# A change to a kernel

A Trainium2 kernel in raw Bass. Each change is traced through the code before it is run; then its result is given, and at the end why.

## The inputs

From the reference program:

~~~python
D_MODEL = 1024
BATCH = 1
SEQ = 1024
DEPTH = 1
N_MIXERS = 2
MLSTM_HEADS = 4
MLSTM_DK = 128
MLSTM_DV = D_MODEL // MLSTM_HEADS
MLSTM_CHUNK = 128
QK_WIDTH = MLSTM_HEADS * MLSTM_DK
V_WIDTH = MLSTM_HEADS * MLSTM_DV
N_GATE_COLS = 4 * MLSTM_HEADS
MLSTM_IN_WIDTH = 2 * QK_WIDTH + 2 * V_WIDTH + N_GATE_COLS
FORGET_BIAS = 3.0
POOL_WINDOWS = (2, 4, 8, 16)
POOL_GROUPS = len(POOL_WINDOWS)
POOL_GROUP_WIDTH = D_MODEL // POOL_GROUPS
D_FF = 4 * D_MODEL
PLE_DIM = 256
N_MLSTM_LAYERS = (DEPTH + N_MIXERS - 1) // N_MIXERS
N_POOL_LAYERS = DEPTH // N_MIXERS
EPS = 1e-6
RWKV_HEADS = 8
RWKV_HEAD_DIM = 64
RWKV_WIDTH = RWKV_HEADS * RWKV_HEAD_DIM
DECAY_LORA = 64
ICLR_LORA = 64
GN_EPS = 64e-5
ATT_HEADS = 8
ATT_HEAD_DIM = 64
ATT_WIDTH = ATT_HEADS * ATT_HEAD_DIM
KV_LATENT = 128
IDX_HEADS = 8
IDX_HEAD_DIM = 64
TOPK_MAX = 256
Q_BLOCK = 128
NUM_BUCKETS = 32
MAX_DISTANCE = 128
NORM_EPS = 1e-6
N_SHIFT = 3 * RWKV_WIDTH + DECAY_LORA + ICLR_LORA
N_IN = sum(COL_SIZES)
def setup_inputs(seed=0):
    out = dict(first_inputs(seed))
    for name, value in second_inputs(seed + 1).items():
        if name != "x":
            out[name + "_2"] = value
    return out
def setup_inputs(seed=0):
    import zlib
    import numpy as np
    out = dict(_drawn_inputs(seed))
    spreads = {}
    factors = {'norm_ple': 8.0,
     'ple_gate_b': 8.0,
     'ada_b_2': 5.023,
     'norm_g_2': 4.541,
     'w2_2': 5.173,
     'a0_2': 2.76,
     'k_k_2': 74.681,
     'k_a_2': 3.061,
     'lnx_g_2': 58.431,
     'lnx_b_2': 200.0,
     'kv_norm_g_2': 8.0,
     'w_uk_2': 4.048,
     'rel_bias_2': 23.42}
    for name, (base, spread) in spreads.items():
        noise = np.random.default_rng([zlib.crc32(name.encode()), seed]).standard_normal(out[name].shape)
        drawn = base * np.exp(spread * noise) if base else spread * noise
        out[name] = __import__('jax').numpy.asarray(drawn.astype(out[name].dtype))
    for name, factor in factors.items():
        out[name] = (out[name] * factor).astype(out[name].dtype)
    return out
~~~

## The kernel

This version passes the check below. Parts that the changes do not touch are left out, as marked.

~~~python
import numpy as np
import concourse.bass as bass
from concourse import mybir
from concourse.alu_op_type import AluOpType as ALU
F32 = mybir.dt.float32
F32R = mybir.dt.float32r
ACT = mybir.ActivationFunctionType
AX = mybir.AxisListType.X
P = 128
T = 1024
D = 1024
HALF = 512
# ... lines 13 to 20 left out
SLOTS = 4
# ... lines 22 to 110 left out
class Stream:
    def __init__(self, nc, m, name):
# ... lines 113 to 115 left out
        self.hi_ready = S(f"{name}_weights_hi")
        self.lo_ready = S(f"{name}_weights_lo")
# ... lines 118 to 120 left out
    def loads(self, sp, weights, units, others=None):
# ... lines 122 to 128 left out
        with sp.Fori(1, units // 2) as i:
            for s in range(2):
                sp.wait_ge(self.lo_ready, i * 2 + (s - 1))
                load(i * 2 + s, s)
        if units % 2:
            sp.wait_ge(self.lo_ready, units - 2)
            load(units - 1, 0)
    def hi(self, act, n, s):
        act.wait_ge(self.loaded[s], (n - s) * 8 + 16)
        act.wait_ge(self.products, n * 2)
        self.nc.scalar.copy(self.m.w_hi[:, s, :], self.m.w_raw[:, s, :]).then_inc(self.hi_ready, 1)
    def his(self, act, units):
        act.wait_ge(self.loaded[0], 16)
        self.nc.scalar.copy(self.m.w_hi[:, 0, :], self.m.w_raw[:, 0, :]).then_inc(self.hi_ready, 1)
# ... lines 143 to 147 left out
    def los(self, pool, units):
        m = self.m
        def lo(n, s):
            pool.wait_ge(self.hi_ready, n + 1)
            self.nc.gpsimd.tensor_tensor(m.w_lo[:, s, :], m.w_raw[:, s, :], m.w_hi[:, s, :].bitcast(F32),
                                         ALU.subtract).then_inc(self.lo_ready, 1)
# ... lines 154 to 167 left out
    def multiply(self, pe, units, hi, lo):
        def unit(n, s):
            pe.wait_ge(self.lo_ready, n + 1)
# ... lines 171 to 179 left out
    def drain(self, eng, hf, units, take, credit=2, per_unit=None):
# ... lines 181 to 190 left out
    st = Stream(nc, m, name)
# ... lines 192 to 218 left out
class Units:
    def __init__(self, nc, m, name, halves):
        S = new_semaphore(nc)
        self.nc, self.m, self.units = nc, m, len(halves)
        self.upto = [sum(halves[:n + 1]) for n in range(len(halves))]
        self.loaded = [S(f"{name}_loaded{q}") for q in range(SLOTS)]
        self.hi_ready, self.lo_ready = S(f"{name}_hi_ready"), S(f"{name}_lo_ready")
        self.products = S(f"{name}_half_products")
    def load(self, sp, n, weights):
        if n >= SLOTS:
            sp.wait_ge(self.products, self.upto[n - SLOTS])
        sp.dma_start(self.m.raw4[:, n % SLOTS, :], weights).then_inc(self.loaded[n % SLOTS], 16)
    def hi(self, act, n):
        act.wait_ge(self.loaded[n % SLOTS], 16 * (n // SLOTS + 1))
        self.nc.scalar.copy(self.m.hi4[:, n % SLOTS, :], self.m.raw4[:, n % SLOTS, :]).then_inc(self.hi_ready, 1)
    def lo(self, pool, n):
        pool.wait_ge(self.hi_ready, n + 1)
        self.nc.gpsimd.tensor_tensor(self.m.lo4[:, n % SLOTS, :], self.m.raw4[:, n % SLOTS, :],
                                     self.m.hi4[:, n % SLOTS, :].bitcast(F32), ALU.subtract).then_inc(self.lo_ready, 1)
    def tile_product(self, n, k, bank, hf, hi, lo):
        m, nc, s = self.m, self.nc, n % SLOTS
        w, out = slice(k * P, (k + 1) * P), m.ps[:, bank, :]
        nc.tensor.matmul(out, m.hi4[:, s, w], m.rounded(hi + k, half(hf)), start=(k == 0), stop=False)
        nc.tensor.matmul(out, m.hi4[:, s, w], m.rounded(lo + k, half(hf)), start=False, stop=False)
        return nc.tensor.matmul(out, m.lo4[:, s, w], m.rounded(hi + k, half(hf)), start=False, stop=(k == KT - 1))
    def half_product_at(self, pe, n, bank, hi_at, lo_at, ready=None):
        m, nc, s = self.m, self.nc, n % SLOTS
        out = m.ps[:, bank, :]
        pe.wait_ge(self.lo_ready, n + 1)
        for k in range(KT):
# ... lines 249 to 251 left out
            nc.tensor.matmul(out, m.hi4[:, s, w], hi_at(k), start=(k == 0), stop=False)
            nc.tensor.matmul(out, m.hi4[:, s, w], lo_at(k), start=False, stop=False)
            last = nc.tensor.matmul(out, m.lo4[:, s, w], hi_at(k), start=False, stop=(k == KT - 1))
        last.then_inc(self.products, 1)
    def half_product(self, pe, n, bank, hf, hi, lo, taken, before, ready=None):
        pe.wait_ge(self.lo_ready, n + 1)
# ... lines 258 to 286 left out
def mlstm_front(nc, m):
    S = new_semaphore(nc)
    earlier = len(IN_USE)
    st = Units(nc, m, "in", [2] * FRONT)
# ... lines 291 to 329 left out
    with nc.Block() as block:
        @block.sync
        def _(sp):
# ... lines 333 to 341 left out
            for n in range(2, FRONT):
# ... lines 343 to 349 left out
                elif n == 6:
# ... lines 351 to 356 left out
                elif n == 8:
# ... lines 358 to 365 left out
                elif n == 10:
# ... lines 367 to 373 left out
                elif n == 13:
                    sp.wait_ge(max_ready, 1)
                    sp.dma_start(m.d["scan_rows"][0], mx).then_inc(rows_stored, 16)
                elif n == 15:
# ... lines 378 to 387 left out
        def _(pe):
# ... lines 389 to 413 left out
            pe.wait_ge(st.lo_ready, 2)
# ... lines 415 to 519 left out
        def _(dve):
            step = Steps(dve, dstep)
            def rest_of_x(k):
                dve.wait_ge(x_hi, k + 1)
                dve.wait_ge(x_squared, k + 1)
                nc.vector.scalar_tensor_tensor(m.rounded(XR + k), m.chunk(XR + k), m.par("norm_mix", k),
                                               m.rounded(XF + k).bitcast(F32), ALU.mult, ALU.subtract).then_inc(x_lo, 1)
# ... lines 527 to 552 left out
            for n in range(1, FRONT):
# ... lines 554 to 563 left out
                if n == 3:
# ... lines 565 to 567 left out
                    step.done(nc.vector.scalar_tensor_tensor(lf, frow, 0.0, e1, ALU.min, ALU.subtract))
                    for rs, ts, _ in dirs:
                        step.done(nc.vector.tensor_tensor_scan(b[rs, ts], lf[rs, ts], zero[rs], 0.0, ALU.add, ALU.add))
                    step.done(nc.vector.tensor_tensor(g, irow, b, ALU.subtract))
# ... lines 572 to 603 left out
def mlstm_scan(nc, m):
    units = SCAN_UNITS
# ... lines 606 to 639 left out
    with nc.Block() as block:
        @block.sync
        def _(sp):
            for u in range(2, n_units + 2):
# ... lines 644 to 652 left out
                if n >= 0 and n % 2 == 0 and n < 2 * SLOTS:
# ... lines 654 to 816 left out
class Mlp:
# ... lines 818 to 828 left out
    def lo(self, f, i, o):
        return self.m.rounded(*quarter((OP_DOWN if f % 2 else OP_UP)[i], o))
# ... lines 831 to 834 left out
    def ring_hi(self, s):
        j = s % RING
        return self.m.hi4[:, j, 0:HALF] if j < SLOTS else self.m.rounded(RING_HIGH + j - SLOTS, half(0))
    def ring_lo(self, s):
        j = s % RING
        return self.m.hi4[:, j, HALF:2 * HALF] if j < SLOTS else self.m.rounded(RING_HIGH + j - SLOTS, half(1))
    def ring_raw(self, s):
        j = s % RING
        return self.m.wbuf[:, SLOTS + j, HALF:2 * HALF] if j < SLOTS else self.m.chunk(RING_HIGH + j - SLOTS, half(1))
    def a11(self, o):
        return self.m.raw4[:, o, 0:HALF]
    def a12(self, o):
        return self.m.raw4[:, o, HALF:2 * HALF]
# ... lines 848 to 886 left out
    hi, lo = {(0, 0): (B11, B21), (1, 0): (T2, OP_HI[0]), (1, 1): (T1, T3), (0, 1): (T4, B22)}[k // 4, hf]
# ... lines 888 to 891 left out
def rest_of_gate_input(nc, m, dve, k):
    dve.wait_ge(m.o_hi, k + 1)
    nc.vector.scalar_tensor_tensor(m.rounded(ORAW + k), m.chunk(ORAW + k), m.par("norm_mix", k),
                                   m.rounded(OX + k).bitcast(F32), ALU.mult, ALU.subtract).then_inc(m.o_lo, 1)
# ... lines 896 to 914 left out
def block_one_tail(nc, m):
    S = new_semaphore(nc)
    W0, P0, A0 = KT, 2 * KT, 4 * KT
    NA = 10
    st = m.tail
    J_W, J_P, J_A = 2 * W0, 2 * P0, 2 * P0 + 2 * KT
# ... lines 921 to 973 left out
    def source(n):
        if n < W0:
            return m.d["w_in"][FRONT + n]
        if n < P0:
            return m.d["w_out"][n - W0]
        if n < A0:
            return m.d["w_pgate"][(n - P0) % KT]
        return m.d["w_att"][ATT_ORDER[(n - A0) % NA]]
    with nc.Block() as block:
        @block.sync
        def _(sp):
# ... lines 985 to 993 left out
            def after_attention_unit(i):
# ... lines 995 to 1001 left out
                elif i == 2:
                    store_residual(0)
                elif i == 8:
                    sp.wait_ge(bias_copied, 1)
                    sp.dma_start(m.d["bias_rows"], brow).then_inc(bias_stored, 16)
                elif i == 10:
# ... lines 1008 to 1010 left out
                elif i == 12:
# ... lines 1012 to 1016 left out
                elif i == 11:
                    store_residual(1)
                elif i == 13:
                    sp.wait_ge(taken, J_A + NA + 2)
                    for q in range(2):
                        sp.dma_start(m.chunk(KD, rows=slice(64 * q, 64 * q + 64)), m.chunk(KW, rows=slice(0, 64))).then_inc(kd_loaded, 16)
            def load_top(f, o):
                if f == 0:
                    sp.wait_ge(st.products, st.upto[P0 - SLOTS + o])
# ... lines 1026 to 1029 left out
                sp.dma_start(m.raw4[:, o, :], m.d["w_mlp"][KT * f + o]).then_inc(mlp.top_loaded[o], 16)
# ... lines 1031 to 1078 left out
            for n in range(SLOTS, st.units):
                st.load(sp, n, source(n))
                if n == W0 + SLOTS - 1:
# ... lines 1082 to 1084 left out
                if n == P0 - 1:
                    feed_mlp()
                if n == P0 + SLOTS - 1:
# ... lines 1088 to 1092 left out
                after_attention_unit(n - SLOTS - A0)
# ... lines 1094 to 1097 left out
        def _(pe):
# ... lines 1099 to 1135 left out
            pe.wait_ge(st.lo_ready, 2)
# ... lines 1137 to 1146 left out
            for n in range(W0, P0):
                full(n, GH_T, GL_T, gated_ready if n == W0 else None)
            def wait_bank(f, i, o):
                t = taken_before(f)
                if f % 2 == 0:
# ... lines 1152 to 1156 left out
                    elif i == P2:
# ... lines 1158 to 1162 left out
                    elif i in (P5, P6):
                        pe.wait_ge(mlp.taken, t + o + 1)
                    elif i in (P7, P3):
# ... lines 1166 to 1168 left out
                else:
                    if i == P1:
                        pe.wait_ge(mlp.taken, t - PAIRS + o + 1)
                    elif i == P2:
# ... lines 1173 to 1176 left out
            def wait_operand(f, i, k):
                if is_split(f):
                    pe.wait_ge(mlp.op_lo, mlp.op_lo_0 + PAIRS * split_before(f, i) + k + 1)
                elif k == 0:
# ... lines 1181 to 1257 left out
            for i in range(2 * KT):
                hf, u = divmod(i, KT)
                n, j = P0 + i, J_P + i
# ... lines 1261 to 1269 left out
                elif i >= 6:
# ... lines 1271 to 1277 left out
            def absorbed(hf, h):
# ... lines 1279 to 1282 left out
                if h == 0:
                    pe.wait_ge(taken, J_A + NA * hf + 6)
# ... lines 1285 to 1288 left out
            def after_unit(i):
                hf, u = divmod(i, NA)
# ... lines 1291 to 1293 left out
                if u == 3:
                    pe.wait_ge(taken, J_A + NA * hf + 2)
# ... lines 1296 to 1300 left out
                if NA <= i < NA + 4:
                    for h in (2 * (i - NA), 2 * (i - NA) + 1):
                        absorbed(0, h)
                if i >= 2 * NA - 4:
                    for h in (2 * (i - 2 * NA + 4), 2 * (i - 2 * NA + 4) + 1):
                        absorbed(1, h)
            for i in range(2 * NA):
                hf, u = divmod(i, NA)
                n, j = A0 + i, J_A + i
# ... lines 1310 to 1315 left out
        def _(act):
# ... lines 1317 to 1325 left out
            def weights_hi(s):
# ... lines 1327 to 1329 left out
                elif s < SLOTS:
                    act.wait_ge(st.products, st.upto[P0 - SLOTS + s])
# ... lines 1332 to 1335 left out
                elif i == P4:
# ... lines 1337 to 1340 left out
            def operand_hi(t):
# ... lines 1342 to 1349 left out
                elif o == 0 and b:
# ... lines 1351 to 1356 left out
                elif i in (P1, P2, P3):
# ... lines 1358 to 1370 left out
            def keep_bank(f, i, o):
# ... lines 1372 to 1376 left out
                elif i == P5:
# ... lines 1378 to 1385 left out
            def second_input(e):
# ... lines 1387 to 1391 left out
                elif e < 8:
                    act.wait_ge(mlp.products, PER_PHASE * LAST + PAIRS * (P5 + 1))
                elif e >= 12:
                    act.wait_ge(mlp.products, PER_PHASE * LAST + PAIRS * (P6 + 1))
                nc.scalar.mul(m.rounded(*n2_place(k, hf)[0]), x, m.par("norm_ple", k)).then_inc(n2_hi, 1)
            def second_square(e):
# ... lines 1398 to 1400 left out
                elif e - 4 in (1, 2, 3):
                    act.wait_ge(x2_added, e - 4)
                elif e > 8:
# ... lines 1404 to 1441 left out
            for n in range(W0, P0):
                if n + 2 < P0:
                    st.hi(act, n + 2)
                else:
                    weights_hi(n + 2 - P0)
                for hf in range(2):
                    if n == P0 - 1 and hf:
# ... lines 1449 to 1459 left out
            for s in range(MP):
# ... lines 1461 to 1484 left out
                if s in (MP - 3, MP - 2):
                    st.hi(act, P0 + s - (MP - 3))
# ... lines 1487 to 1516 left out
            st.hi(act, P0 + 2)
            st.hi(act, P0 + 3)
# ... lines 1519 to 1522 left out
            for i in range(2 * KT):
                if i != 1:
                    st.hi(act, P0 + max(i + 3, 4))
# ... lines 1526 to 1537 left out
            for i in range(2 * NA):
                if A0 + i + 3 < st.units:
                    st.hi(act, A0 + i + 3)
# ... lines 1541 to 1547 left out
                hf, u = divmod(i, NA)
                if u == 1:
                    act.wait_ge(taken, J_A + NA * hf + 1)
                    act.wait_ge(s1_added, 2 * KT - 2)
                    nc.scalar.activation(ckv_r[hf], m.chunk(CKV, half(hf)), ACT.Square).then_inc(ckv_squared, 1)
                if u == 4:
                    root(ckv_r[hf], ckv_var, hf + 1, ckv_rooted)
                if i == 8:
                    act.wait_ge(bias_ready, 1)
                    nc.scalar.copy(brow, m.ps[0:AH, 5, 0:NDIST]).then_inc(bias_copied, 1)
                if NA <= i < NA + 4:
                    take_absorbed(0, 2 * (i - NA))
                if i >= 2 * NA - 4:
                    take_absorbed(1, 2 * (i - 2 * NA + 4))
        @block.gpsimd
        def _(pool):
            def add_square(j, before, squared, added):
                k, hf = divmod(j - before, 2)
                if k:
                    pool.wait_ge(squared, 2 * k + hf + 1)
                    nc.gpsimd.tensor_tensor(S1[hf], S1[hf], sq[hf], ALU.add).then_inc(added, 1)
            def weights_lo(s):
                f, i, o = where(s)
                if rest_by_pool(s):
                    pool.wait_ge(mlp.w_hi, mlp.w_hi_0 + s + 1)
                    nc.gpsimd.tensor_tensor(mlp.ring_lo(s), mlp.weights_raw(s), mlp.ring_hi(s).bitcast(F32), ALU.subtract
                                            ).then_inc(mlp.w_lo[1], 1)
            def add_second_square(e):
                k, hf = X2_ORDER[e]
                if e not in (0, 4):
                    pool.wait_ge(x2_squared, e + 1)
                    if e > 1:
                        pool.wait_ge(x2_added, e - 1 if e < 5 else e - 2)
                    nc.gpsimd.tensor_tensor(S1[hf], S1[hf], sq4[e % 4], ALU.add).then_inc(x2_added, 1)
            def rest_of_heads(f):
                for hf in range(2):
                    pool.wait_ge(g_hi, 2 * f + hf + 1)
                    nc.gpsimd.tensor_tensor(m.rounded(GL_T + f, half(hf)), m.chunk(GL_T + f, half(hf)),
                                            m.rounded(GH_T + f, half(hf)).bitcast(F32), ALU.subtract).then_inc(g_lo, 1)
            for n in range(W0):
                st.lo(pool, n + 2)
                for f in T_AFTER.get(n - 1, ()):
                    if f < LO_LAST:
                        rest_of_heads(f)
            for n in range(W0, P0):
                if n + 2 < P0:
                    st.lo(pool, n + 2)
                k = n - W0
                for hf in range(2):
                    if k >= 2:
                        pool.wait_ge(x_added, 2 * k + hf - 3)
                    add_square(2 * n + hf, J_W, x_squared, x_added)
            for s in range(MP):
                if s + HI_LEAD < MP:
                    weights_lo(s + HI_LEAD)
                if s >= 3:
                    f, i, o = where(s - 3)
                    if f == LAST and i in (P2, P7, P3, P4):
                        add_second_square(PAIRS * (P2, P7, P3, P4).index(i) + o)
                if s in (MP - 3, MP - 2):
                    st.lo(pool, P0 + s - (MP - 3))
            add_second_square(2 * KT - 3)
            add_second_square(2 * KT - 2)
            add_second_square(2 * KT - 1)
            def add_square_of_second_half(i):
                u = i - KT
                if u > 0:
                    pool.wait_ge(x3_squared, 2 * i + 1)
                    pool.wait_ge(s1_added, KT - 1 + u - 1)
                    nc.gpsimd.tensor_tensor(S1[1], S1[1], sq[0], ALU.add).then_inc(s1_added, 1)
            def add_gained(i):
                hf, u = divmod(i, KT)
                add_square_of_second_half(i)
                if u:
                    pool.wait_ge(x3_squared, 2 * i + 2)
                    if u > 1:
                        pool.wait_ge(s2_added, (KT - 1) * hf + u - 1)
                    nc.gpsimd.tensor_tensor(S2[hf], S2[hf], sq[1], ALU.add).then_inc(s2_added, 1)
            for i in range(2 * KT):
                if i == 2:
                    pool.wait_ge(p_hi, 2)
                    nc.gpsimd.tensor_tensor(m.rounded(PR, n=2), m.chunk(PR, n=2), m.rounded(PHI, n=2).bitcast(F32),
                                            ALU.subtract).then_inc(p_lo, 1)
# ... lines 1631 to 1647 stand in the diff
                k, hf = X2_REST_ORDER[r]
                hi, lo = n2_place(k, hf)
                dve.wait_ge(n2_hi, X2_ORDER.index((k, hf)) + 1)
                dve.wait_ge(mlp.products, PER_PHASE * LAST + PAIRS * ((P2, P7, P3, P4)[r // 4] + 1))
                nc.vector.scalar_tensor_tensor(m.rounded(*lo), m.chunk(TX + k, half(hf)), m.par("norm_ple", k),
                                               m.rounded(*hi).bitcast(F32), ALU.mult, ALU.subtract).then_inc(n2_lo, 1)
            def sum_inputs(k):
                def tile(c):
                    return m.chunk(*quarter(c, k % 4))
                dve.wait_ge(mlp.x_made, mlp.x_made_0 + 2 * k + 2)
                if k < 4:
                    nc.vector.tensor_tensor(tile(T1), tile(T3), tile(B11), ALU.subtract).then_inc(mlp.x_summed, 1)
                else:
                    dve.wait_ge(mlp.x_summed, k - 3)
                    nc.vector.tensor_tensor(tile(T3), tile(B22), tile(T3), ALU.subtract).then_inc(mlp.x_summed, 1)
                    nc.vector.tensor_tensor(tile(T2), tile(B22), tile(T1), ALU.subtract).then_inc(mlp.x_summed, 1)
                    dve.wait_ge(mlp.x_summed, 4 + 3 * (k - 4) + 2)
                    nc.vector.tensor_tensor(tile(T4), tile(B21), tile(T2), ALU.subtract).then_inc(mlp.x_summed, 1)
            def operand_lo(t):
                f, i, o = where(t)
                if not is_split(f):
                    return
                wait_operand_used(mlp, dve, f, i, o)
                dve.wait_ge(mlp.op_hi, mlp.op_hi_0 + PAIRS * split_before(f, i) + o + 1)
                nc.vector.tensor_tensor(mlp.lo(f, i, o), mlp.raw(f, i, o), mlp.hi(f, i, o).bitcast(F32), ALU.subtract
                                        ).then_inc(mlp.op_lo, 1)
            def weights_lo(s):
                f, i, o = where(s)
                if rest_by_pool(s):
                    return
                dve.wait_ge(mlp.w_hi, mlp.w_hi_0 + s + 1)
                if i == P5:
                    dve.wait_ge(mlp.summed, sums_made(f, P6, o))
                nc.vector.tensor_tensor(mlp.ring_lo(s), mlp.weights_raw(s), mlp.ring_hi(s).bitcast(F32), ALU.subtract
                                        ).then_inc(mlp.w_lo[0], 1)
            def sum_weights(s):
                f, i, o = where(s)
                if i in (P5, P7, P3):
                    dve.wait_ge(mlp.products, s - RING + 1)
                    dve.wait_ge(mlp.top_loaded[o], 16 * (f + 2))
                    dve.wait_ge(mlp.low_loaded[o], 16 * (f + 2))
                if i == P5:
                    nc.vector.tensor_tensor(mlp.ring_raw(s), mlp.a21(o), mlp.a22(o), ALU.add).then_inc(mlp.summed, 1)
                    dve.wait_ge(mlp.summed, sums_made(f, P5, o))
                    if f:
                        wait_weights_lo(mlp, dve, PER_PHASE * (f - 1) + PAIRS * P6 + o)
                    nc.vector.tensor_tensor(mlp.s2(o), mlp.ring_raw(s), mlp.a11(o), ALU.subtract).then_inc(mlp.summed, 1)
                elif i == P7:
                    nc.vector.tensor_tensor(mlp.ring_raw(s), mlp.a11(o), mlp.a21(o), ALU.subtract).then_inc(mlp.summed, 1)
                elif i == P3:
                    dve.wait_ge(mlp.summed, sums_made(f, P6, o))
                    nc.vector.tensor_tensor(mlp.ring_raw(s), mlp.a12(o), mlp.s2(o), ALU.subtract).then_inc(mlp.summed, 1)
            def root_inverse(hf):
                dve.wait_ge(rooted, hf + 1)
                nc.vector.reciprocal(R[hf], R[hf]).then_inc(inverse, 1)
            def first_relu(f, o):
                h = mlp.raw(1, P1, o)
                dve.wait_ge(inverse, 1)
                dve.wait_ge(mlp.taken, taken_before(f) + o + 1)
                nc.vector.scalar_tensor_tensor(h, h, 0.0, R[0], ALU.max, ALU.mult).then_inc(mlp.relu, 1)
            def take_hidden(s):
                f, i, o = where(s)
                t, g = taken_before(f), f // 2
                dve.wait_ge(mlp.products, s + 1)
                if i == P2:
                    h = mlp.raw(1, P1, o)
                    dve.wait_ge(mlp.copied, mlp.copied_0 + copies_made(f, P1, o))
                    nc.vector.tensor_tensor(h, mlp.bank2(o), h, ALU.add).then_inc(mlp.taken, 1)
                    if f:
                        first_relu(f, o)
                elif i == P7:
                    h = mlp.c22(o)
                    dve.wait_ge(mlp.copied, mlp.copied_0 + copies_made(f, P5, o))
                    nc.vector.tensor_tensor(h, mlp.bank1(o), h, ALU.add).then_inc(mlp.taken, 1)
                    dve.wait_ge(inverse, 2)
                    dve.wait_ge(mlp.taken, t + PAIRS + o + 1)
                    nc.vector.scalar_tensor_tensor(h, h, 0.0, R[1], ALU.max, ALU.mult).then_inc(mlp.relu, 1)
                elif i == P3:
                    h = mlp.c12(o)
                    dve.wait_ge(mlp.copied, mlp.copied_0 + copies_made(f, P6, o))
# ... lines 1728 to 1730 left out
                elif i == P4:
# ... lines 1732 to 1741 left out
            def sum_hidden(f, o):
# ... lines 1743 to 1748 left out
                nc.vector.tensor_tensor(t1, mlp.c12(o), b11, ALU.subtract).then_inc(mlp.h_summed, 1)
                dve.wait_ge(mlp.h_summed, mlp.h_summed_0 + a + 2 * o + 1)
                nc.vector.tensor_tensor(t2, mlp.c22(o), t1, ALU.subtract).then_inc(mlp.h_summed, 1)
            def sum_hidden_last(f, o):
# ... lines 1753 to 1757 left out
                nc.vector.tensor_tensor(mlp.raw(1, P4, o), mlp.raw(1, P2, o), mlp.raw(1, P6, o), ALU.subtract).then_inc(mlp.h_summed, 1)
            def sum_hidden_third(f, o):
                if f == 0 and o == 0:
                    dve.wait_ge(mlp.stored[P7], 32)
                nc.vector.tensor_tensor(mlp.raw(1, P7, o), mlp.c22(o), mlp.c12(o), ALU.subtract).then_inc(mlp.h_summed, 1)
# ... lines 1763 to 1770 left out
            def rest_of_last_heads(f):
                for hf in range(2):
                    dve.wait_ge(g_hi, 2 * f + hf + 1)
                    nc.vector.tensor_tensor(m.rounded(GL_T + f, half(hf)), m.chunk(GL_T + f, half(hf)),
                                            m.rounded(GH_T + f, half(hf)).bitcast(F32), ALU.subtract).then_inc(g_lo_last, 1)
# ... lines 1776 to 1815 left out
            for n in range(W0, P0):
                k = n - W0
                for hf in range(2):
# ... lines 1819 to 1824 left out
                    if n == P0 - 1 and hf == 0:
# ... lines 1826 to 1832 left out
                if n == P0 - 2:
# ... lines 1834 to 1886 left out
                if f == LAST and i == P3 and o:
                    rest_of_second_input(4 + o - 1)
                if f == LAST and i == P4 and o == 0:
                    rest_of_second_input(7)
                if f == LAST and i == P4 and o >= 2:
                    rest_of_second_input(8 + o - 2)
            take_output(MP - 1)
            for r in range(10, 2 * KT):
                rest_of_second_input(r)
            dve.wait_ge(summed, 3)
            nc.vector.tensor_scalar(token_stat, m.ps[:, 6, 0:8], 1.0 / D, EPS, ALU.mult, ALU.add).then_inc(variance, 1)
            dve.wait_ge(rooted, 3)
            nc.vector.reciprocal(token_stat, token_stat).then_inc(inverse, 1)
            for hf in range(2):
                dve.wait_ge(spread, hf + 1)
                nc.vector.tensor_copy(R[hf], m.ps[:, 7 - hf, :]).then_inc(spread_copied, 1)
            def scale_gate(i):
                hf, u = divmod(i, KT)
                j = J_P + i
                dve.wait_ge(st.products, j + 1)
                if i >= 3:
                    dve.wait_ge(x3_ready, i - 2)
                if i == 0:
                    dve.wait_ge(spread_copied, 2)
                nc.vector.tensor_tensor(work[i % 3], m.ps[:, j % 4, :], R[hf], ALU.mult).then_inc(taken, 1)
            def add_gated(i):
                hf, u = divmod(i, KT)
                x = m.chunk(TX + u, half(hf))
                dve.wait_ge(sigmoid_ready, i + 1)
                dve.wait_ge(pe_products, i + 1)
                nc.vector.tensor_tensor(work[i % 3], work[i % 3], m.ps[:, 4 + i % 2, :], ALU.mult).then_inc(pe_taken, 1)
                dve.wait_ge(pe_taken, i + 1)
                nc.vector.tensor_tensor(x, x, work[i % 3], ALU.add).then_inc(x3_ready, 1)
            def add_square(u):
                if u:
                    dve.wait_ge(x3_squared, 2 * u + 1)
                    if u > 1:
                        dve.wait_ge(s1_added, u - 1)
                    nc.vector.tensor_tensor(S1[0], S1[0], sq[0], ALU.add).then_inc(s1_added, 1)
            def join_variance(hf):
                v2, v1 = join_stat[hf][:, 0:4], join_stat[hf][:, 4:8]
                dve.wait_ge(j_summed, hf + 1)
                nc.vector.tensor_scalar(v2, m.ps[:, 6, 0:4], 1.0 / D, None, ALU.mult).then_inc(mod_steps, 1)
                nc.vector.tensor_scalar(v1, m.ps[:, 6, 4:8], 1.0 / D, EPS, ALU.mult, ALU.add).then_inc(mod_steps, 1)
                dve.wait_ge(mod_steps, 7 + 2 * hf)
                nc.vector.scalar_tensor_tensor(v2, v1, EPS, v2, ALU.mult, ALU.add).then_inc(j_var, 1)
            def join_inverse(hf):
                dve.wait_ge(j_rooted, hf + 1)
                nc.vector.reciprocal(join_stat[hf], join_stat[hf]).then_inc(j_inverse, 1)
            def joined(hf, k):
                if k == 0:
                    dve.wait_ge(j_copied, 2 * hf + 1)
                nc.vector.scalar_tensor_tensor(m.chunk(AL_T + k, half(hf)), m.chunk(TX + k, half(hf)), g_join[:, k:k + 1],
                                               S2[hf], ALU.mult, ALU.mult).then_inc(y_ready, 1)
            def rest_of_joined(hf, k):
                dve.wait_ge(h_hi, hf * KT + k + 1)
                y = m.chunk(AL_T + k, half(hf))
                nc.vector.scalar_tensor_tensor(m.rounded(AL_T + k, half(hf)), y, m.mod[:, k:k + 1],
                                               m.rounded(AH_T + k, half(hf)).bitcast(F32), ALU.add, ALU.subtract).then_inc(h_lo, 1)
            def residual(hf, k):
                x = m.chunk(TX + k, half(hf))
                if k == 0:
                    dve.wait_ge(j_copied, 2 * hf + 2)
                nc.vector.scalar_tensor_tensor(x, x, m.par("norm_final", k), S1[hf], ALU.mult, ALU.mult).then_inc(res_ready, 1)
            def latent_steps(hf, u):
                if u == 3:
                    dve.wait_ge(ckv_summed, hf + 1)
                    nc.vector.tensor_scalar(ckv_r[hf], m.ps[:, 4, :], 1.0 / P, EPS, ALU.mult, ALU.add).then_inc(ckv_var, 1)
                if u == 4:
                    dve.wait_ge(ckv_rooted, hf + 1)
                    nc.vector.reciprocal(ckv_r[hf], ckv_r[hf]).then_inc(ckv_inverse, 1)
                    dve.wait_ge(ckv_inverse, hf + 1)
                    nc.vector.scalar_tensor_tensor(m.chunk(LT, half(hf)), m.chunk(CKV, half(hf)), m.par("kv_norm", 0),
                                                   ckv_r[hf], ALU.mult, ALU.mult).then_inc(lat_ready, 1)
                if u == 5:
                    dve.wait_ge(wi_turned, hf + 1)
                    nc.vector.tensor_copy(m.wi[:, 4 * hf:4 * hf + 4, :],
                                          m.ps[:, 5, :].rearrange("p (a b) -> p a b", a=4)[:, :, 64:64 + AH]).then_inc(wi_copied, 1)
            def take_absorbed(hf, h):
                q = KT * hf + h
# ... lines 1967 to 1974 stand in the diff
                    dve.wait_ge(p_hi, 1)
                    nc.vector.tensor_tensor(m.rounded(PW, n=2), m.chunk(PW, n=2), m.rounded(PWH, n=2).bitcast(F32),
                                            ALU.subtract).then_inc(p_lo, 1)
                if i >= 2:
                    add_gated(i - 2)
                    if i - 2 < KT:
                        add_square(i - 2)
                if i == KT + 2:
                    join_variance(0)
                if i >= KT + 4:
                    for k in range(2 * (i - KT - 4), 2 * (i - KT - 3)):
                        joined(0, k)
                    for k in range(2 * (i - KT - 4), 2 * (i - KT - 3)):
                        rest_of_joined(0, k)
            for i in (2 * KT - 2, 2 * KT - 1):
                add_gated(i)
            for i in range(2 * NA):
                hf, u = divmod(i, NA)
# ... lines 1993 to 1998 stand in the diff
                    join_inverse(1)
                if i in (5, 6, 7):
                    for k in range(3 * (i - 5), min(KT, 3 * (i - 4))):
                        joined(1, k)
                    for k in range(3 * (i - 5), min(KT, 3 * (i - 4))):
                        rest_of_joined(1, k)
                if i < 2:
                    for k in range(4 * i, 4 * i + 4):
                        residual(0, k)
                if i in (8, 9):
                    for k in range(4 * i - 32, 4 * i - 28):
                        residual(1, k)
                latent_steps(hf, u)
                if NA <= i < NA + 4:
                    take_absorbed(0, 2 * (i - NA) + 1)
                if i >= 2 * NA - 4:
                    take_absorbed(1, 2 * (i - 2 * NA + 4) + 1)
    for sem in m.scan_only:
        IN_USE.remove(sem)
        nc.release_semaphore(sem)
def score_rows(m, b):
    n = P * (b + 1)
    if b == T // P - 1:
        return m.chunk(SCORE_LAST)
    at = sum(P * (c + 1) for c in range(2, b))
    return m.flat(SCORES, 4)[:, at:at + n]
def make_select_stream(nc, m):
    retire_semaphores(m)
    m.hn = Units(nc, m, "hn", [2] * HN_UNITS)
PERIOD = 16
OTHERS = list(range(13, HN_UNITS))
HN_ORDER = [12] + [n for p in range(RP) for n in [4 + p, p, 8 + p] + OTHERS[5 * p:5 * p + 5]] + OTHERS[5 * RP:]
HN_FUNCS = [ACT.Identity] * 13 + [ACT.Silu] * 8 + [ACT.Sigmoid] * 16
DECAY = float(np.exp(-0.5))
NORM_FLOOR = 1e-24
PK, PR_, PKK, PA, PW_, PC = 28, 29, 30, 31, 33, 36
INVERT_AT, BONUS_AT, MARK_AFTER = [21, 77, 121, 158], [41, 92, 133, 169], [13, 21, 33, 45, 59]
def group_at(j, first):
    p, rest = divmod(j - 3 - first, PERIOD)
    return p if rest == 0 and 0 <= p < RP else None
def select_and_project(nc, m):
    S = new_semaphore(nc)
    st = m.hn
    idx_ready, relu_done, relu_used, masked = S("idx_ready"), S("relu_done"), S("relu_used"), S("idx_masked")
    relus = ([m.tflat[:, q * T:(q + 1) * T] for q in range(4)] + [m.chunk(KW), m.xtra[:, 0:T]]
             + [m.wflat[:, (2 * SLOTS - 2 + q) * 1024:(2 * SLOTS - 1 + q) * 1024] for q in range(2)])
    NR = len(relus)
    index_units = [(b, h) for b in range(2, T // P) for h in range(AH)]
    NI = len(index_units)
    topk_step, marked, selected, taken = S("topk_step"), S("rows_marked"), S("selected"), S("hn_bank_taken")
    stored = [S(f"hn_stored{u}") for u in range(2)]
    consts_ready, mixed_raw, shifted, tanh_done, lora_loaded = S("mix_consts"), S("mix_parts"), S("shifted"), S("lora_tanh"), S("lora_loaded")
    kk_raw, squared, summed, clamped, rooted = S("kk_raw"), S("kk_squared"), S("kk_summed"), S("kk_clamped"), S("kk_rooted")
    inverse, kk_ready, factor_ready, neg_ready = S("kk_inverse"), S("kk_ready"), S("key_factor"), S("decay_negated")
    lora_products, lora_taken = S("lora_products"), S("lora_taken")
    k_ready, b_ready, cum_ready, before_ready = S("k_ready"), S("b_ready"), S("cum_ready"), S("cum_before_ready")
    keep_ready = S("keep_ready")
    rr_ready, bonus_in, bonus_summed, bonus_out = S("rr_ready"), S("bonus_ready"), S("bonus_summed"), S("bonus_weighted")
    e1_ready, e2_ready, e3_ready = S("decay_before"), S("decay"), S("decay_inverse")
    ra_ready, r_ready, ends_ready, rk_ready, rb_ready = S("ra_ready"), S("r_ready"), S("decay_ends"), S("rk_ready"), S("rb_ready")
    v_stored, ra_stored, bonus_stored, r_stored, rk_stored, rb_stored = [
        S(x + "_stored") for x in ("v", "ra", "bonus", "r", "rk", "rb")]
    top8 = m.gcols[:, 0, 0:8]
    ROUNDS = TOPK // 8
    HALVES = 2 * HN_UNITS
    K, R, KK, A, W, C = [m.chunk(c) for c in (PK, PR_, PKK, PA, PW_, PC)]
    X, LO, V = m.tflat[:, 2048:3072], m.tflat[:, 3072:4096], m.tflat[:, 1024:2048]
    S1 = m.xtra[:, 0:T + 1]
    lora_w = m.xtra[:, T + 32:T + 32 + 2 * P]
    LONG = 14 * RL
    keep = m.flat(SCORES, 4)[:, 25 * P:25 * P + LONG]
    rest_mu, rest_ka = m.decay_b[:, 0:13], m.decay_b[:, 16:16 + RP]
    floor, above = m.decay_b[:, 20:21], m.decay_b[:, 21:22]
    mixes = [n for n in range(HN_UNITS) if HN_ORDER[n] < 13]
    plain = [n for n in range(HN_UNITS) if HN_ORDER[n] >= 13]
    def mixed(unit):
        n = HN_ORDER.index(unit)
        return mixes.index(n) + 1, [R, K, V, LO][unit // 4]
    def key_mix(p):
        return 3 * p + 2
    with nc.Block() as block:
        @block.sync
        def _(sp):
# ... lines 2082 to 2085 left out
            for n in range(SLOTS):
# ... lines 2087 to 2091 left out
            for j in range(HALVES):
                n = j // 2 + SLOTS
# ... lines 2094 to 2121 left out
        def _(pool):
# ... lines 2123 to 2129 left out
            for j in range(HALVES):
# ... lines 2131 to 2144 left out
                if p is not None:
                    pool.wait_ge(cum_ready, 2 * (p + 1))
                    nc.gpsimd.tensor_tensor(W, C, W, ALU.subtract).then_inc(before_ready, 1)
# ... lines 2148 to 2393 left out
    units = [(b, h) for b in range(NB) for h in range(AH)]
# ... lines 2395 to 2571 left out
def rwkv_scan(nc, m):
# ... lines 2573 to 2590 left out
    st = t[:, 2560:2816].rearrange("p (a v) -> p a v", a=RP)
# ... lines 2592 to 2634 left out
    with nc.Block() as block:
# ... lines 2636 to 2829 left out
        def _(pool):
# ... lines 2831 to 2835 left out
            for i in range(NPAIR):
# ... lines 2837 to 2854 left out
                else:
                    pool.wait_ge(attn_hi, k + 1)
                    nc.gpsimd.tensor_tensor(m.rounded(YB + k), m.chunk(YB + k), m.rounded(YB_HI + k).bitcast(F32), ALU.subtract
# ... lines 2858 to 2990 left out
def finish_outputs(nc, m, out):
    S = new_semaphore(nc)
    st = m.finish
# ... lines 2994 to 3012 left out
    def pair_product(pe, j, n, out_chunk, hf, hi, lo, ready=None, tiles=range(4)):
        s, nn = n % SLOTS, out_chunk % 2
        if 0 in tiles:
            pe.wait_ge(st.lo_ready, n + 1)
# ... lines 3017 to 3020 left out
        for k in tiles:
# ... lines 3022 to 3025 left out
            nc.tensor.matmul(o, m.hi4[:, s, w], m.rounded(hi + k, half(hf)), start=(k == 0), stop=False)
            nc.tensor.matmul(o, m.hi4[:, s, w], m.rounded(lo + k, half(hf)), start=False, stop=False)
            last = nc.tensor.matmul(o, m.lo4[:, s, w], m.rounded(hi + k, half(hf)), start=False, stop=(k == 3))
        if 3 in tiles:
            last.then_inc(st.products, 1)
    with nc.Block() as block:
        @block.sync
        def _(sp):
# ... lines 3034 to 3043 left out
            for n in range(SLOTS, 2 * PASS):
# ... lines 3045 to 3056 left out
        def _(pe):
# ... lines 3058 to 3086 left out
            for i in range(2 * KT):
                hf, u = divmod(i, KT)
                n, j = 2 * PASS + i, JO + i
                pe.wait_ge(st.lo_ready, n + 1)
                pe.wait_ge(taken, j - 3 if i >= 4 else j - 7)
                for k in range(KT):
                    if i == 0 or i == KT:
                        pe.wait_ge(m_lo, 2 * k + hf + 1)
                    w, o, s = slice(k * P, (k + 1) * P), m.ps[:, j % 4, :], n % SLOTS
                    hi, lo = MERGED_HI[k], GB_AT[k]
                    nc.tensor.matmul(o, m.hi4[:, s, w], m.rounded(hi, half(hf)), start=(k == 0), stop=False)
                    nc.tensor.matmul(o, m.hi4[:, s, w], m.rounded(lo, half(hf)), start=False, stop=False)
                    last = nc.tensor.matmul(o, m.lo4[:, s, w], m.rounded(hi, half(hf)), start=False, stop=(k == KT - 1))
# ... lines 3100 to 3213 left out
        def _(dve):
# ... lines 3215 to 3219 left out
            def rest_of_rwkv(n):
                p, hf = unit[n]
                dve.wait_ge(y_hi, n + 1)
                nc.vector.tensor_tensor(m.rounded(RC + p, half(hf)), rwkv(p, hf), m.rounded(F_HI + p, half(hf)).bitcast(F32),
                                        ALU.subtract).then_inc(y_lo, 1)
            def rest_of_merged(c):
                for hf in range(2):
                    dve.wait_ge(m_hi, 2 * c + hf + 1)
                    g = m.chunk(GB_AT[c], half(hf))
                    nc.vector.tensor_tensor(m.rounded(GB_AT[c], half(hf)), g, m.rounded(MERGED_HI[c], half(hf)).bitcast(F32),
                                            ALU.subtract).then_inc(m_lo, 1)
# ... lines 3231 to 3304 left out
def build(nc, stop=None):
# ... lines 3306 to 3318 left out
    m.wbuf = sb("wbuf", [P, 2 * SLOTS, 1024])
    regions = [sb(f"region{q}", [P, 8, T]) for q in range(5)]
    regions_r = [rounded(f"region{q}_rounded", [P, 8, T], at + 4 * (2 * SLOTS + 8 * q) * 1024) for q in range(5)]
    m.w_hi = rounded("weights_hi", [P, 2, 1024], at + 4 * 2048)
    m.w_lo = rounded("weights_lo", [P, 2, 1024], at + 4 * 4096)
    m.lo4 = rounded("weights_lo_in_place", [P, SLOTS, 1024], at)
    m.hi4 = rounded("weights_hi_by_slot", [P, SLOTS, 1024], at + 4 * SLOTS * 1024)
# ... lines 3326 to 3345 left out
    m.raw4 = m.wbuf[:, 0:SLOTS, :]
# ... lines 3347 to 3351 left out
    m.values = nc.alloc_sbuf_tensor_at("values_by_head", [P, NC, MH, DV + 1], F32, offset=at + 4 * (2 * SLOTS + VT) * 1024)
# ... lines 3353 to 3435 left out
~~~

## The check

Each version is built for the chip and then run in the instruction-level simulator with its race detector on. The run must end, and the outputs must be finite and agree with the reference within bounds. A version can fail by a data race, a semaphore race, a deadlock, NaN or inf, wrong values, a read of memory that it has not written, or a refusal by the build. The simulator fills memory that was never written with NaN and refuses most reads of bytes that still belong to an earlier tile.

## Change 1, to the kernel above

~~~diff
--- before.py
+++ after.py
@@ -1631,17 +1631,10 @@
                 if i == 0:
                     st.lo(pool, P0 + 2)
                     st.lo(pool, P0 + 3)
-                elif i == 1:
-                    st.lo(pool, P0 + 4)
-                else:
-                    st.lo(pool, P0 + i + 3)
                 if i >= 2:
                     add_gained(i - 2)
             add_gained(2 * KT - 2)
             add_gained(2 * KT - 1)
-            for i in range(2 * NA):
-                if A0 + i + 3 < st.units:
-                    st.lo(pool, A0 + i + 3)
         @block.vector
         def _(dve):
             def rest_of_second_input(r):
@@ -1967,8 +1960,14 @@
                 dve.wait_ge(res_stored, 16 * KT * (hf + 1))
                 dve.wait_ge(qabs_products, q + 1)
                 nc.vector.tensor_scalar(m.chunk(QABS + h, half(hf)), m.ps[:, 7, :], 0.125, None, ALU.mult).then_inc(qabs_emptied[1], 1)
+            def unit_lo(n):
+                dve.wait_ge(st.hi_ready, n + 1)
+                nc.vector.tensor_tensor(m.lo4[:, n % SLOTS, :], m.raw4[:, n % SLOTS, :], m.hi4[:, n % SLOTS, :].bitcast(F32),
+                                        ALU.subtract).then_inc(st.lo_ready, 1)
             for i in range(2 * KT):
                 scale_gate(i)
+                if i:
+                    unit_lo(P0 + i + 3)
                 if i == KT + 3:
                     join_inverse(0)
                 if i == 0:
@@ -1993,6 +1992,8 @@
                 j = J_A + i
                 dve.wait_ge(st.products, j + 1)
                 nc.vector.tensor_copy(m.chunk(QA + ATT_ORDER[u], half(hf)), m.ps[:, j % 4, :]).then_inc(taken, 1)
+                if A0 + i + 3 < st.units:
+                    unit_lo(A0 + i + 3)
                 if i == 2:
                     join_variance(1)
                 if i == 3:
~~~

### Trace

1. The hunks, in diff order.
 - Pool: `st.lo` is removed for units P0+4 to P0+2*KT+2 in the gate loop, and for the attention units. `st.lo(pool, P0 + 2)` and `st.lo(pool, P0 + 3)` stay at i = 0.
 - Vector: a new `unit_lo(n)` waits on `st.hi_ready`, subtracts in slot n % 4 and increments `st.lo_ready`. It is called as `unit_lo(P0 + i + 3)` for i = 1 to 15.
 - Vector: `unit_lo(A0 + i + 3)` is called in the attention loop while A0 + i + 3 < st.units.

2. Coverage. KT = 8, so P0 = 16 and A0 = 32, while NA = 10 gives 20 attention trips. If every trip has its unit, st.units is 52. Pool keeps units up to 19. Vector does unit 20 at i = 1, 27 at i = 8 and 34 at i = 15. Attention does 35 at i = 0, 45 at i = 10 and 51 at i = 16, then the guard stops. Each unit from 20 to 51 is done exactly once, so the total count of `lo_ready` is unchanged.

3. Legality and bytes. The operands of `unit_lo` match those of `Units.lo`: `lo4` out, `raw4` in, and `hi4` viewed as F32. `lo4` starts at `at`, the base of `wbuf`, so it overlays `raw4` exactly. The write is in place, element for element, with both inputs on all 128 partitions. The subtraction has two tensor inputs; the Trainium skill's VectorE page says a two-source op reaches only the 2x_1P mode, so no split-port overlap applies. The operands are legal.

4. Is data written before it is read? `unit_lo(20)` waits for `hi_ready` 21. Activation issues that increment after `loaded[0]` reaches 16*(20//4+1) = 96, so raw and hi of slot 0 both hold unit 20. The refill of slot 0 for unit 24 waits for `products >= upto[20]`, and PE reads unit 20 only after its `lo_ready` wait. Slot reuse depends on that wait really meaning unit 20 is done, which makes the meaning of the count the next question.

5. Who increments `lo_ready` at the change of engine? After units 0 to 17 it is 18. Pool then adds units 18 and 19. Vector adds unit 20. PE waits for n + 1: 19 for unit 18, 20 for unit 19 and 21 for unit 20. The first two waits are correct only if Pool's increments precede Vector's.
 In the old code all three came from Pool, and its queue gave the order. Now two independent engines add to one count.

6. Is Pool's unit 19 ordered before Vector's unit 20? The chain leading to `unit_lo(20)`:
 - `scale_gate(1)` waits `st.products >= J_P + 2`, that is, the product of unit 17. That product needs `lo_ready` 18 only.
 - `unit_lo(20)` waits `hi_ready` 21. Activation issues `st.hi(act, P0 + 2)`, `st.hi(act, P0 + 3)`, then at i = 0 `st.hi(act, P0 + 4)`. `Units.hi` waits only for the load.
 - `load(20)` waits `products >= upto[16]` = 33, the product of unit 16, which needs `lo_ready` 17.
 None of these printed waits is raised by Pool after lo(18) or lo(19).

7. Could Pool be behind at that moment? Before lo(18) it performs `add_second_square(2 * KT - 3)` and its two successors, each waiting on `x2_squared` and `x2_added`. Vector passes `dve.wait_ge(summed, 3)`, `rooted` 3 and `spread` before `scale_gate(0)`; those plausibly follow the second squares and so cover that part. They do not cover lo(19), which comes later in Pool's queue. Two Pool subtractions of 1024 columns are slow work; the skill's GPSIMD page puts a two-input op at about 2.6 cycles per element.

8. Could another semaphore close it? `p_lo` is raised by Vector at i = 0 and by Pool at i = 2, and Pool's increment follows lo(19) in its program. If PE waited for `p_lo` 2 before issuing the product of unit 17, then Vector's wait on that product would include Pool's lo(19). PE's lines 1261 to 1277 are left out, so where that wait stands is not shown. On Vector the printed consumer is `add_gated(i - 2)`, which waits on `pe_products` first at i = 2, after both `unit_lo(20)` at i = 1 and `unit_lo(21)` at i = 2. On the printed lines nothing else joins Pool to Vector here.

9. The consequence on a late Pool. `lo_ready` is 19, Vector's unit 20 makes it 20, and PE's wait for 20 is met with lo(19) unfinished. PE's wait for 20 can be met by Pool's increment or by Vector's, which is a semaphore race. Reading `lo4` slot 3 while Pool writes it would be the data race that follows.

10. The later trips. From unit 21 onward all increments are Vector's, in queue order. `scale_gate(4)` waits for the product of unit 20, and PE issues in order behind the units 18 and 19 waits. At A0 the producer is still Vector, so no second change of engine occurs.

11. Does the new wait on Vector block a cycle? At i = 2, `unit_lo(21)` needs hi(21), issued at the start of Activation's trip 2. The load of unit 21 needs only the product of unit 17, already waited for. In a middle trip, i = 8, unit 27 needs load(27) after the product of unit 23, and `scale_gate(8)` has waited for unit 24. In attention, i = 16 needs hi(51) after the product of unit 47, while Vector has waited for unit 48. Activation's `root` at u = 4 needs `ckv_var`, raised on Vector at u = 3, a trip earlier. No cycle appears in the printed lines; Activation's lines 1526 to 1537 are left out.

12. The removed Pool waits. `add_gained` keeps its own waits on `x3_squared`, `s1_added` and `s2_added`, so S1, S2 and sq do not depend on the removed `hi_ready` waits.

13. Weighing. Coverage, operands and slots hold, and no deadlock is visible. The one open place is the handover of `lo_ready` between units 19 and 20, where two engines increment without a printed order and PE waits on the intermediate counts. A hidden `p_lo` wait early on PE could close it, so the doubt is real. The forecast is a semaphore race.

Verdict before the run: it fails with a semaphore race (chance of passing: 40 in 100).

### Result

The version failed with a semaphore race.

~~~text
SemaphoreRace: DVE (I-13449) increments semaphore 105:tail_lo_ready from 20 to 21 and is not ordered after PE (I-7783)'s wait for it >= 20, which can be met by Pool (I-10800) (incremented it to 20) and also by this update: on hardware the wait may pass after either.
~~~

## Trying a fix

Steps 5 and 6 found this handover. Here DVE's unit 20 raises `tail_lo_ready` from 20 to 21; PE's wait for 20 guards unit 19, Pool's last. A DVE wait for `P0 + 4` before `unit_lo(20)` supplies the missing order; later increments follow in DVE's queue.

~~~diff
--- before.py
+++ after.py
@@ -1968,4 +1968,6 @@
                 scale_gate(i)
                 if i:
+                    if i == 1:
+                        dve.wait_ge(st.lo_ready, P0 + 4)
                     unit_lo(P0 + i + 3)
                 if i == KT + 3:
~~~

DVE's first increment now follows Pool's increment to 20, which PE's waits for 19 and 20 count, so neither can be met early. Pool's units 18 and 19 need no later DVE work on the printed lines, so a deadlock looks unlikely. The main risk is another order that Pool's removed `hi_ready` waits supplied, such as for `p_lo`, whose PE waits are left out, or a cycle through left-out Activation lines. Chance of passing: 77 in 100.

The patched version passed the check.

The run confirms that Vector's wait before unit 20 removes the reported race and adds no deadlock; the patched version was not run on a chip. It cures the fault and gives up only Vector running ahead of Pool's subtraction for unit 19. The forecast says Pool's increment to 20 is one "which PE's waits for 19 and 20 count"; the wait for 19 counts increments only up to 19, and Pool's queue puts the twentieth after them.

## Why change 1 failed

A wait for at least a count names a unit only if each increment it does not count is ordered after the wait or after the increments it does count. Here Vector's increment for unit 20 was ordered after neither. Before the change Pool's queue kept that order. On a chip the values could be wrong: the Trainium skill's overview says engines synchronize only through semaphores, so PE could multiply with unit 19's low part unfinished. Not run.

The trace in hindsight. The forecast of a semaphore race was right. Steps 5 and 6 decided it, and they hold. Recounted: J_P is 32, so `scale_gate(1)` waits for 34 products. Step 9 works out PE's wait for 20 and unit 19; the message names the same wait, which step 5 also lists. Step 8's doubt, a `p_lo` wait in PE's left-out lines, is settled: no hidden wait gave the order. Step 11's view on a cycle rests partly on left-out Activation lines; the patched version, which adds another Vector wait, ran to its end.

To carry over. When part of a series of increments moves to a second engine while a reader takes the count as a unit number, check that each increment a wait does not count is ordered after that wait or after the increments it counts. A wait by the new engine for the old engine's last increment is one way to get this.
